# A change to a kernel

A Trainium2 kernel in raw Bass for eight cores. Each change is traced through the code before it is run; then its result is given, and at the end why.

## The inputs

From the reference program:

~~~python
D_MODEL = 1024
BATCH = 16
SEQ = 256
DEPTH = 2
DEC_BATCH = 8
DEC_SEQ = 1024
GRID_W = 64
D_RNN = 1024
RNN_BLOCKS = 8
RNN_BW = D_RNN // RNN_BLOCKS
RG_C = 8.0
LRU_CONV_W = 4
LRU_PAD = (2, 1)
N_FOURIER_GROUPS = 4
FOURIER_GW = 128
D_FOURIER = N_FOURIER_GROUPS * FOURIER_GW
D_CONF = 512
CONF_CONV_W = 31
CONF_PAD = (15, 15)
D_SC = 512
SC_CONV_W = 3
SC_PAD = (1, 1)
N_BRANCH = 4
D_FF = 2816
FFN_CONV_W = 3
EPS = 1e-6
F32 = jnp.float32
D_IN = 2 * D_RNN + D_FOURIER + 2 * D_CONF + 3 * D_SC + N_BRANCH * D_MODEL
SPLIT_POINTS = (
    D_RNN,
    2 * D_RNN,
    2 * D_RNN + D_FOURIER,
    2 * D_RNN + D_FOURIER + 2 * D_CONF,
    2 * D_RNN + D_FOURIER + 2 * D_CONF + 3 * D_SC,
)
def setup_inputs(seed: int = 0) -> dict:
    key = jax.random.key(seed)
    ks = iter(jax.random.split(key, 40))
    nrm = lambda shape, s: jax.random.normal(next(ks), shape, F32) * s
    gain = lambda shape: 1.0 + 0.01 * jax.random.normal(next(ks), shape, F32)
    u = jax.random.uniform(next(ks), (DEPTH, 2, D_RNN), F32, 0.9, 0.999)
    a0 = u ** (1.0 / RG_C)
    lam = jnp.log(a0) - jnp.log1p(-a0)
    return {
        "x_prompt": nrm((BATCH, SEQ, D_MODEL), 1.0),
        "x_sample": nrm((DEC_BATCH, DEC_SEQ, D_MODEL), 1.0),
        "state_lru": nrm((DEC_BATCH, DEPTH, 2, D_RNN), 0.5),
        "c": nrm((DEC_BATCH, D_MODEL), 1.0),
        "c_ctx": nrm((D_MODEL,), 1.0),
        "norm1_g": gain((DEPTH, D_MODEL)),
        "norm2_g": gain((DEPTH, D_MODEL)),
        "w_mod": nrm((DEPTH, D_MODEL, 6 * D_MODEL), 0.5 * D_MODEL ** -0.5),
        "b_mod": nrm((DEPTH, 6 * D_MODEL), 0.01),
        "w_in": nrm((DEPTH, D_MODEL, D_IN), D_MODEL ** -0.5),
        "b_gate": nrm((DEPTH, N_BRANCH, D_MODEL), 0.01),
        "lru_conv_w": nrm((DEPTH, LRU_CONV_W, D_RNN), LRU_CONV_W ** -0.5),
        "lru_conv_b": nrm((DEPTH, D_RNN), 0.01),
        "lru_wa": nrm((DEPTH, 2, RNN_BLOCKS, RNN_BW, RNN_BW), RNN_BW ** -0.5),
        "lru_ba": nrm((DEPTH, 2, D_RNN), 0.01),
        "lru_wx": nrm((DEPTH, 2, RNN_BLOCKS, RNN_BW, RNN_BW), RNN_BW ** -0.5),
        "lru_bx": nrm((DEPTH, 2, D_RNN), 0.01),
        "lru_lam": lam,
        "lru_out": nrm((DEPTH, D_RNN, D_MODEL), D_RNN ** -0.5),
        "fourier_out": nrm((DEPTH, D_FOURIER, D_MODEL), D_FOURIER ** -0.5),
        "conf_dw_w": nrm((DEPTH, CONF_CONV_W, D_CONF), CONF_CONV_W ** -0.5),
        "conf_dw_b": nrm((DEPTH, D_CONF), 0.01),
        "conf_ln_g": gain((DEPTH, D_CONF)),
        "conf_ln_b": nrm((DEPTH, D_CONF), 0.01),
        "conf_out": nrm((DEPTH, D_CONF, D_MODEL), D_CONF ** -0.5),
        "sc_conv_w": nrm((DEPTH, SC_CONV_W, D_SC), SC_CONV_W ** -0.5),
        "sc_conv_b": nrm((DEPTH, D_SC), 0.01),
        "sc_out": nrm((DEPTH, D_SC, D_MODEL), D_SC ** -0.5),
        "w_o": nrm((DEPTH, D_MODEL, D_MODEL), D_MODEL ** -0.5),
        "ffn_up": nrm((DEPTH, D_MODEL, 2 * D_FF), D_MODEL ** -0.5),
        "ffn_conv_w": nrm((DEPTH, FFN_CONV_W, FFN_CONV_W, 2 * D_FF), 1.0 / FFN_CONV_W),
        "ffn_conv_b": nrm((DEPTH, 2 * D_FF), 0.01),
        "ffn_down": nrm((DEPTH, D_FF, D_MODEL), D_FF ** -0.5),
        "final_g": gain((D_MODEL,)),
    }
~~~

## The kernel

This version passes the check below. Parts that the changes do not touch are left out, as marked.

~~~python
import numpy as np
from contextlib import ExitStack
import concourse.bass as bass
import concourse.mybir as mybir
from concourse.bass_utils import run_bass_kernel_spmd
F32 = mybir.dt.float32
BF16 = mybir.dt.bfloat16
AF = mybir.ActivationFunctionType
ALU = mybir.AluOpType
D = 1024
DEPTH = 2
D_IN = 9216
# ... lines 13 to 41 left out
    def up(self, name, *key, by=1):
        sem = self.sem(name)
        self.count[name] += by
        self.now[(name,) + key] = self.count[name]
        return sem, by
# ... lines 47 to 53 left out
    def take(self, *key):
        i = self.n
        self.n += 1
        self.m.now[("turn", self.name) + key] = i
        self.m.now[("whose", self.name, i)] = key
        return i % self.size
    def slot(self, *key):
        return self.m.look(("turn", self.name) + key, 0) % self.size
    def free(self, mark, *key):
        self.m.now[("freed", self.name) + key] = mark
    def before(self, *key):
        i = self.m.look(("turn", self.name) + key, 0) - self.size
        return None if i < 0 else self.m.known[("freed", self.name) + self.m.known[("whose", self.name, i)]]
# ... lines 67 to 69 left out
    def wait_ge(self, mark):
        if mark is None:
            return
        sem, val = self.m.at(*mark)
        if self.seen.get(mark[0], 0) < val:
            self.seen[mark[0]] = val
            self.h.wait_ge(sem, val)
BLOCKS = (0, 1, 2)
CONF_GROUPS = [(0, 9), (9, 9), (18, 9), (27, 4)]
FFN_TAPS = [(kr, kc) for kr in range(3) for kc in range(3)]
UNITS = ("F", "B", "P")
def cols(b):
    return slice(512 * b, 512 * b + 512)
def seqs(b, ap):
    return ap.rearrange("p (s l) -> p s l", s=2) if b == 0 else ap
def rows(b, ap):
    return ap.rearrange("p (s l) -> p s l", s=2) if b == 0 else ap.rearrange("p (r c) -> p r c", c=64)
def window(pad, pl, pr, b, k):
    wd = pl + 256 + pr
    if b == 0:
        return pad[:, 0:2 * wd].rearrange("p (s w) -> p s w", s=2)[:, :, k:k + 256]
    o = 2 * wd + 512 * (b - 1) + k
    return pad[:, o:o + 512]
# ... lines 93 to 106 left out
def fillers(l):
    out = []
    for g in range(5):
        if g < 4:
            out += [("zf", g, b, 8) for b in BLOCKS]
        if g:
            out.append(("st2p", g - 1, 0, 4))
# ... lines 114 to 135 stand in the diff
    return out
SHARES = [shares(l) for l in range(DEPTH)]
# ... lines 138 to 140 left out
def program(known):
# ... lines 142 to 168 left out
    with ExitStack() as ctx:
        def sb(name, shape, dt):
            return ctx.enter_context(nc.sbuf_tensor(name, list(shape), dt))
        M = Marks(nc, ctx, known)
        hT = sb("hT", [128, 8, 1536], BF16)
        X = sb("X", [128, 12288], F32)
# ... lines 175 to 183 left out
        consts = sb("consts", [128, 8], F32)
# ... lines 185 to 190 left out
        small = sb("small", [128, 64], F32)
        ps = ctx.enter_context(nc.psum_tensor("ps", [128, 8, 512], F32))
# ... lines 193 to 198 left out
        act1 = amb(0, 12288).rearrange("p (c t) -> p c t", c=8)
# ... lines 200 to 205 left out
        x32 = amf(49152, 1536)
        xb = amb(55296, 1536)
# ... lines 208 to 217 left out
        cpad = [amb(61504 + 3264 * i, 1626) for i in range(4)]
        cdg = [amb(74560 + 2304 * i, 128 * n).rearrange("p (k n) -> p k n", k=n) for i, (_, n) in enumerate(CONF_GROUPS)]
        tgs = [amf(82560 + 2048 * i, 512) for i in range(3)]
        uc = X[:, 0:6144].rearrange("p (c t) -> p c t", c=4)
# ... lines 222 to 230 left out
        ffact = amb(0, 33792).rearrange("p (c t) -> p c t", c=22)
        fpad = [amb(67584 + 3408 * i, 1704) for i in range(4)]
        gas = [amf(81216 + 2048 * i, 512) for i in range(4)]
        PL4 = Ring(M, "psl", 4)
        PF4 = Ring(M, "psf", 4)
        WS = Ring(M, "ws", 4)
# ... lines 237 to 245 left out
        def bankL(*key):
            return PL4.slot(*key)
        def bankF(*key):
            return 4 + PF4.slot(*key)
        def pcol(l, name, a=0, n=None):
            o, c = PL[name]
            return pp[:, l, o + a:o + a + (c - a if n is None else n)]
# ... lines 253 to 261 left out
        def half(slot):
            return slot[:, :, :].rearrange("p a b -> p (a b)").rearrange("p (k n) -> p k n", k=16)
# ... lines 264 to 313 left out
        def pe_program(h):
            w = Waits(h, M)
            def take_l(*key):
                i = PL4.take(*key)
                w.wait_ge(PL4.before(*key))
                return i
# ... lines 320 to 323 left out
            def weights(*name):
                s = WS.slot(*name)
                w.wait_ge(("ws%d" % s,) + name)
                return wsl[s]
# ... lines 328 to 337 left out
            def ones(l, n, b, tiles):
                w.wait_ge(("ones",))
                for c in tiles:
                    i_ = take_f("nrm", l, n, b) if c == 0 else bankF("nrm", l, n, b)
                    w.wait_ge(("sq", l, n, b, c))
                    h.matmul(ps[:, i_, :], lhsT=onesb[:, :], rhs=sqs[n][SQ.slot(l, n, b, c)], start=c == 0,
                             stop=c == 7).then_inc(*M.up("one", l, n, b, c))
                    SQ.free(("one", l, n, b, c), l, n, b, c)
# ... lines 346 to 361 left out
            def gelu_zg(l, g):
                ws = weights(l, "in", g)
                for b in BLOCKS:
                    for jj in range(4):
# ... lines 366 to 372 stand in the diff
                w.wait_ge(("wx%d" % s, l, c))
                for b in BLOCKS:
                    proj(ps[:, take_f("zx", l, c, b), :], wxs[s], 0, l, 1, b).then_inc(*M.up("zx_ps", l, c, b))
                WX.free(("zx_ps", l, c, 2), l, c)
            def lru_conv(l, c):
                dg = dgs[DG.slot("lru", l, c)]
                w.wait_ge(("dg", "lru", l, c))
                for b in (1, 2, 0):
                    w.wait_ge(("lru_pad", l, c, b if b == 0 else 2))
                    i_ = take_l("xc", l, c, b)
# ... lines 383 to 448 left out
            def in_tile(l, g, name, c, b):
                ws = weights(l, "in", g)
                proj(ps[:, take_f(name, l, c, b), :], ws, c, l, 1, b).then_inc(*M.up(name + "_ps", l, c, b))
                if (c, b) == (3, 2):
                    WS.free((name + "_ps", l, c, b), l, "in", g)
            def branch_out(l, br):
                for hh in range(2):
                    wo, nk = (weights(l, "lruout", hh), 8) if br == 0 else (wide(weights(l, "out", br)), 4)
                    ws = weights(l, "in", 10 + 2 * br + hh)
                    for mq in range(4):
                        m = 4 * hh + mq
# ... lines 460 to 466 stand in the diff
                                    lhs, rhs = wo[:, k, mq * 128:(mq + 1) * 128], act1[:, k, cols(b)]
                                else:
                                    w.wait_ge((("yf", l, k, b), ("yc", l, k, b), ("yd", l, k, b))[br - 1])
# ... lines 470 to 489 stand in the diff
                    w.wait_ge(("ucb", l, b, c))
# ... lines 491 to 495 left out
            def short_conv(l):
                w.wait_ge(("dg", "sc", l))
# ... lines 498 to 506 stand in the diff
                i_ = take_l("wo", l, m, b)
                for k in range(8):
                    w.wait_ge(("merged", l, 2, k, b))
                    i = h.matmul(ps[:, i_, :], lhsT=ws[:, k, mq * 128:(mq + 1) * 128], rhs=merged[:, k, cols(b)],
# ... lines 511 to 537 stand in the diff
                dg = dgs[DG.slot("ff", l, q)]
# ... lines 539 to 541 left out
                bs = [rows(b, ps[:, take_l("cv", l, q, r, b), :]) for r in range(4)]
# ... lines 543 to 547 left out
            def ffn_up_conv(l):
                for q in range(12):
# ... lines 550 to 560 left out
                        ffn_conv(l, q - 1, 2)
# ... lines 562 to 622 stand in the diff
                branch_out(l, 2)
# ... lines 624 to 630 stand in the diff
                for c in tiles:
                    s = SQ.take(l, n, b, c)
                    w.wait_ge(SQ.before(l, n, b, c))
                    w.wait_ge(x_before(l, n, c, b))
                    h.activation(out=sqs[n][s], in_=xT[:, c, cols(b)], func=AF.Square).then_inc(*M.up("sq", l, n, b, c))
            def root(l, n, b):
                w.wait_ge(("one", l, n, b, 7))
                w.wait_ge(("consts",))
                if b:
                    w.wait_ge(("xn", l, n, 7, b - 1))
# ... lines 641 to 661 stand in the diff
                if c:
                    w.wait_ge(("lru_ps", l, c - 1, "P", 1))
# ... lines 664 to 680 stand in the diff
                        i_ = bankL("gate", l, c, u, gate, 0)
                        w.wait_ge(("lru_ps", l, c, u, gate))
                        for d in range(2):
                            if c > 1:
                                w.wait_ge(("h", l, c - 2, u, d, 1) if gate == 0 else ("ya", l, c - 2, 0))
                            h.activation(out=out[2 * (c % 2) + d], in_=ps[:, i_ + d, :], func=AF.Tanh,
                                         bias=dcol(l, bias, d * 8 + c, 1), scale=0.5
# ... lines 688 to 720 left out
            def filler(l, f):
# ... lines 722 to 729 left out
                elif name in ("st2p", "st2"):
# ... lines 731 to 734 left out
                    PF4.free(("yf", l, g, b), "yf", l, g, b)
                elif name == "zb":
                    w.wait_ge(("cpadz", l, "conf"))
                    w.wait_ge(("zb_ps", l, g, b))
# ... lines 739 to 759 stand in the diff
                for c in range(4):
                    w.wait_ge(("uc", l, c, b))
                    h.activation(out=ucb[c], in_=uc[:, c, cols(b)], func=AF.Copy).then_inc(*M.up("ucb", l, b, c))
                    h.activation(out=ucq[c], in_=uc[:, c, cols(b)], func=AF.Square).then_inc(*M.up("ucq", l, b, c))
            def conf_mean(l, b):
                w.wait_ge(("stat_ps", l, b))
                h.activation(out=mean[b], in_=ps[:, bankL("mean", l, b), :], func=AF.Copy,
                             scale=1.0 / 512).then_inc(*M.up("mean", l, b))
                PL4.free(("mean", l, b), "mean", l, b)
            def conf_std(l, b):
                w.wait_ge(("var", l, b))
                h.activation(out=var[b], in_=var[b], func=AF.Sqrt, bias=ceps, scale=1.0).then_inc(*M.up("std", l, b))
            def conf_silu(l, b):
                for c in range(4):
                    w.wait_ge(("yc_n", l, c, b))
# ... lines 775 to 783 stand in the diff
                                     func=AF.Copy).then_inc(*M.up("cx_c", l, c, b))
                        PF4.free(("cx_c", l, c, b), "zc", l, c, b)
            def short_conv(l, b):
                for c in range(4):
                    s = SC.take(l, c, b)
                    w.wait_ge(SC.before(l, c, b))
                    w.wait_ge(("sc_ps", l, b))
                    h.activation(out=sct[s], in_=ps[:, bankL("sc", l, c, b), :], func=AF.Identity,
                                 bias=pcol(l, "sc_conv_b", c, 1)).then_inc(*M.up("sc", l, c, b))
# ... lines 793 to 832 left out
            for l in range(DEPTH):
                if l:
                    w.wait_ge(("softplus", l - 1, 8))
                h.activation(out=small[:, 0:16], in_=pcol(l, "lru_lam"), func=AF.Exp,
                             scale=-1.0).then_inc(*M.up("explam", l))
            w.wait_ge(("pg",))
            for ci in range(2):
                h.activation(out=scond[:, :, ci], in_=pg[:, 8 + 8 * ci:16 + 8 * ci],
# ... lines 841 to 856 stand in the diff
                w.wait_ge(("dpl",))
                lru_x(l, 0)
                for c in range(8):
                    for s, u in enumerate(UNITS):
                        lru_unit(l, c, u)
# ... lines 862 to 879 stand in the diff
                    conf_std(l, b)
                for m in range(8):
                    gates(l, 1, m)
# ... lines 883 to 886 left out
                    short_conv(l, b)
# ... lines 888 to 911 stand in the diff
                w.wait_ge(("mod_ps", l, g))
                w.wait_ge(("pp",))
                h.tensor_tensor(out=modT[:, l, :, 4 * g:4 * g + 4],
                                in0=ps[:, bankF("mod", l, g), 0:8].rearrange("p (j n) -> p n j", n=2),
                                in1=pcol(l, "b_mod", 4 * g, 4).unsqueeze(1).to_broadcast([128, 2, 4]),
                                op=ALU.add).then_inc(*M.up("mod", l, g))
                PF4.free(("mod", l, g), "mod", l, g)
            def derive(l, n):
                w.wait_ge(("mod", l, 3 if n == 1 else 9))
# ... lines 921 to 925 left out
            def derive_gate(l):
                w.wait_ge(("mod", l, 5))
# ... lines 928 to 930 left out
                i.then_inc(*M.up("der_g", l))
# ... lines 932 to 940 stand in the diff
                                               in1=rms[n], op0=ALU.mult, op1=ALU.mult).then_inc(*M.up("xn", l, n, c, b))
                        continue
                    s = TM.take(l, n, b, c)
                    w.wait_ge(TM.before(l, n, b, c))
                    h.tensor_tensor(out=tms[n][s], in0=xT[:, c, cols(b)], in1=rms[n],
                                    op=ALU.mult).then_inc(*M.up("xn", l, n, c, b))
            def pad_x(l, c):
                w.wait_ge(("lru_padz", l))
                if c:
                    w.wait_ge(("xc_ps", l, c - 1, 0))
                for b in BLOCKS:
                    w.wait_ge(("zx_ps", l, c, b))
                    h.tensor_copy(out=window(lru_pad, 2, 1, b, 2), in_=seqs(b, ps[:, bankF("zx", l, c, b), :])
                                  ).then_inc(*M.up("lru_pad", l, c, b))
# ... lines 955 to 960 left out
                    h.scalar_tensor_tensor(out=i, in0=i, scalar=1.0, in1=x32[:, 0:512] if u == "P" else x32[:, 512:1536],
                                           op0=ALU.add, op1=ALU.mult).then_inc(*M.up("ix", l, c, u, d))
# ... lines 963 to 999 left out
            def filler(l, f):
# ... lines 1001 to 1012 left out
                elif name == "za":
# ... lines 1014 to 1016 left out
                    h.scalar_tensor_tensor(out=p, in0=p, scalar=1.0, in1=seqs(b, ps[:, bankF("za", l, g, b), :]),
                                           op0=ALU.add, op1=ALU.mult).then_inc(*M.up("glu", l, g, b))
                    PF4.free(("glu", l, g, b), "za", l, g, b)
            def branch_out(l, n, br, m):
                for b in BLOCKS:
# ... lines 1022 to 1032 stand in the diff
                                           op1=ALU.mult).then_inc(*M.up("gated", l, br, m, b))
                    PL4.free(("gated", l, br, m, b), "y", l, br, m, b)
                    w.wait_ge(("gated", l, br, m, b))
                    w.wait_ge(("first", l, m, b) if n == 0 else ("merged", l, n - 1, m, b))
                    h.tensor_tensor(out=merged[:, m, cols(b)], in0=merged[:, m, cols(b)], in1=tg,
                                    op=ALU.add).then_inc(*M.up("merged", l, n, m, b))
                    TG.free(("merged", l, n, m, b), l, br, m, b)
            def conf_var(l, b):
                w.wait_ge(("mean", l, b))
                h.tensor_tensor(out=var[b], in0=mean[b], in1=mean[b], op=ALU.mult).then_inc(*M.up("mean2", l, b))
                w.wait_ge(("mean2", l, b))
                h.scalar_tensor_tensor(out=var[b], in0=ps[:, bankL("msq", l, b), :], scalar=1.0 / 512, in1=var[b],
                                       op0=ALU.mult, op1=ALU.subtract).then_inc(*M.up("var", l, b))
                PL4.free(("var", l, b), "msq", l, b)
# ... lines 1047 to 1055 left out
            def sc_pads(l, c):
                for b in BLOCKS:
                    p = window(cpad[c], 1, 1, b, 1)
                    w.wait_ge(("cx_c", l, c, b))
                    w.wait_ge(("zs_ps", l, c, b))
                    h.tensor_tensor(out=p, in0=p, in1=seqs(b, ps[:, bankF("zs", l, c, b), :]),
                                    op=ALU.mult).then_inc(*M.up("cx", l, c, b))
                    PF4.free(("cx", l, c, b), "zs", l, c, b)
# ... lines 1064 to 1067 left out
                    h.tensor_tensor(out=yd[:, c, cols(b)], in0=sct[SC.slot(l, c, b)], in1=ps[:, bankF("zd", l, c, b), :],
                                    op=ALU.mult).then_inc(*M.up("yd", l, c, b))
                    PF4.free(("yd", l, c, b), "zd", l, c, b)
                    SC.free(("yd", l, c, b), l, c, b)
            def residual(l, m, b):
                w.wait_ge(("wo_ps", l, m, b))
                w.wait_ge(("der_g", l))
                w.wait_ge(("x%d" % b, "re", l))
                h.scalar_tensor_tensor(out=xT[:, m, cols(b)], in0=ps[:, bankL("wo", l, m, b), :],
                                       scalar=dercol(l, b, 16 + m), in1=xT[:, m, cols(b)], op0=ALU.mult,
                                       op1=ALU.add).then_inc(*M.up("x_mid", l, m, b))
                PL4.free(("x_mid", l, m, b), "wo", l, m, b)
# ... lines 1080 to 1088 left out
                    h.tensor_copy(out=grid(fpad[p], b, 1, 1), in_=rows(b, ps[:, bankF("up", l, q, p, b), :])
                                  ).then_inc(*M.up("ff_pad1", l, q, p, b))
# ... lines 1091 to 1123 left out
                h.scalar_tensor_tensor(out=xT[:, m, cols(b)], in0=ps[:, bankL("down", l, m, b), :],
                                       scalar=mcol(l, b, 5, m), in1=xT[:, m, cols(b)], op0=ALU.mult,
                                       op1=ALU.add).then_inc(*M.up("x_out", l, m, b))
# ... lines 1127 to 1150 left out
            h.tensor_copy(out=consts[:, 5:6], in_=consts[:, 1:2]).then_inc(*M.up("dpl"))
# ... lines 1152 to 1158 left out
            for b in BLOCKS:
                inverse(0, 1, b)
# ... lines 1161 to 1177 stand in the diff
                    if s:
                        lru_sum(l, 7, 1 if s == 1 else 0)
                    for f in tail[s * len(tail) // 3:(s + 1) * len(tail) // 3]:
                        filler(l, f)
                if l == 0:
                    derive_gate(0)
                    derive(0, 2)
                for m in range(8):
                    branch_out(l, -1, 0, m)
                for c in range(4):
                    sc_pads(l, c)
                for b in BLOCKS:
                    conf_var(l, b)
                for m in range(8):
                    branch_out(l, 0, 1, m)
                    for part in (2 * m, 2 * m + 1):
# ... lines 1194 to 1198 left out
                    short_conv(l, b)
# ... lines 1200 to 1224 stand in the diff
        def pool_program(h):
            w = Waits(h, M)
            queued = [0]
            def load(n=1):
# ... lines 1229 to 1286 left out
            for l in range(DEPTH):
# ... lines 1288 to 1297 left out
                load(2)
                lru_diag(l, 1)
                for c in range(8):
# ... lines 1301 to 1307 stand in the diff
                w.wait_ge(DG.before("sc", l))
                diag4(dgs[dg], pcol(l, "sc_conv_w").rearrange("p (k a) -> p k a", a=4), 3).then_inc(*M.up("dg", "sc", l))
                load(4)
                w.wait_ge(("uc_ps", l, 2))
# ... lines 1312 to 1317 left out
                load(3)
                load(3)
                w.wait_ge(("merged", l, 2, 7, 2))
                for p in range(4):
# ... lines 1322 to 1330 stand in the diff
                    load(2 if l == 0 else 1)
                if l == 0:
                    load()
                    w.wait_ge(("ffact", l, 21, 2))
                    lru_weights(1, 0)
                load(6)
        def sp_program(h):
# ... lines 1338 to 1341 left out
            src = [xP.rearrange("(c p) t -> p c t", p=128)] + [
# ... lines 1343 to 1348 stand in the diff
                for b in BLOCKS:
                    h.dma_start(out=xT[:, :, cols(b)], in_=src[b] if l == 0 else xkeep[b]
                                ).then_inc(*M.up("x%d" % b, "re", l, by=16))
                if l == 0:
                    for b in BLOCKS:
                        w.wait_ge(("x_out", 0, 7, b))
                        h.dma_start(out=xkeep[b], in_=xT[:, :, cols(b)]).then_inc(*M.up("keep%d" % b, by=16))
# ... lines 1356 to 1453 left out
~~~

## The check

Each version is built for the chip and then run in the instruction-level simulator with its race detector on. The run must end, and the outputs must be finite and agree with the reference within bounds. A version can fail by a data race, a semaphore race, a deadlock, NaN or inf, wrong values, a read of memory that it has not written, or a refusal by the build. The simulator fills memory that was never written with NaN and refuses most reads of bytes that still belong to an earlier tile. The race detector takes semaphore waits and drains, with what follows from them, as order. Queue order serves between TensorE's matmuls and transposes, except in the row-tile case below; on another engine it does not order a compute instruction's write after an earlier compute instruction's read, whatever the distance. It also counts as data races, when nothing orders them, two engines on one PSUM bank and 32-partition quadrant, reads included; two matmuls from different row tiles of one tiling mode into one bank and quadrant; and two Pool instructions in which different Q7 cores both read or both write the same 16 partitions, the cores being counted from each operand's start partition. A wait on an engine's compute instruction covers its earlier compute instructions. Most reads of SBUF or PSUM bytes last written under another tensor's name are refused, padding included.

## Change 1, to the kernel above

~~~diff
--- before.py
+++ after.py
@@ -114,22 +114,23 @@
         if g < 4:
             out += [("st1", g, b, 2) for b in BLOCKS]
     if l == 0:
-        out += [("mod", g, 0, 4) for g in range(4, 12)]
+        out += [("mod", g, 0, 3) for g in range(4, 12)]
     out += [("st2", g, hh, 16) for hh in range(2) for g in range(4)]
     out += [("zb", c, b, 8) for c in range(4) for b in BLOCKS]
     out += [("za", c, b, 8) for c in range(4) for b in BLOCKS]
     return out
 TAIL = 14
+PLACES = (8, 8, 10, 10, 10)
 def shares(l):
     todo = fillers(l)
     todo, tail = todo[:-TAIL], todo[-TAIL:]
     total = sum(f[3] for f in todo)
-    out, done, n = {}, 0, 0
+    out, done, room = {}, 0, 0
     for c in range(8):
-        for s in range(3):
-            n += 1
+        for s, n in enumerate(PLACES):
+            room += n
             out[c, s] = []
-            while todo and done < total * n / 24:
+            while todo and done < total * room / (8 * sum(PLACES)):
                 out[c, s].append(todo.pop(0))
                 done += out[c, s][-1][3]
     out["tail"] = todo + tail
@@ -366,7 +367,9 @@
                         c = 4 * (g - 2) + jj
                         proj(ps[:, take_f("zg", l, c, b), :], ws, jj, l, 1, b).then_inc(*M.up("zg_ps", l, c, b))
                         if g == 2 and b == 0 and jj == 0 and l:
-                            ones(l, 1, 2, (6, 7))
+                            ones(l, 1, 2, range(4, 8))
+                    if g == 2 and b < 2 and l == 0:
+                        ones(0, 1, b + 1, range(8))
                 WS.free(("zg_ps", l, c, b), l, "in", g)
             def zx(l, c):
                 s = WX.slot(l, c)
@@ -460,7 +463,10 @@
                         for b in BLOCKS:
                             proj(ps[:, take_f("g", l, br, m, b), :], ws, mq, l, 1, b
                                  ).then_inc(*M.up("gate_ps", l, br, m, b))
-                            i_ = take_l("y", l, br, m, b)
+                            if br == 0:
+                                conf_taps(l, 4 * (3 * m + b), 4 * (3 * m + b) + 2)
+                            i_ = 4 + PF4.take("y", l, br, m, b) if br == 0 else PL4.take("y", l, br, m, b)
+                            w.wait_ge(PF4.before("y", l, br, m, b) if br == 0 else PL4.before("y", l, br, m, b))
                             for k in range(nk):
                                 if br == 0:
                                     w.wait_ge(("ya", l, k, min(b, 1)))
@@ -470,20 +476,27 @@
                                     lhs, rhs = wo[:, k, m * 128:(m + 1) * 128], (yf, yc, yd)[br - 1][:, k, cols(b)]
                                 i = h.matmul(ps[:, i_, :], lhsT=lhs, rhs=rhs, start=k == 0, stop=k == nk - 1)
                             i.then_inc(*M.up("y_ps", l, br, m, b))
+                            if br == 0:
+                                conf_taps(l, 4 * (3 * m + b) + 2, 4 * (3 * m + b) + 4)
                     WS.free(("gate_ps", l, br, m, b), l, "in", 10 + 2 * br + hh)
                     if br == 0:
                         WS.free(("y_ps", l, br, m, b), l, "lruout", hh)
                 if br:
                     WS.free(("y_ps", l, br, m, b), l, "out", br)
-            def conf_conv(l):
-                for b in BLOCKS:
-                    w.wait_ge(("glu", l, 3, 0 if b == 0 else 2))
-                    bs = [seqs(b, ps[:, take_l("uc", l, c, b), :]) for c in range(4)]
-                    for gi, (k0, n) in enumerate(CONF_GROUPS):
-                        w.wait_ge(("conf_dg", l, gi))
-                        i = conv(bs, cdg[gi], lambda p, k: window(cpad[p], 15, 15, b, k), range(k0, k0 + n),
-                                 k0 == 0, k0 + n == 31)
-                    i.then_inc(*M.up("uc_ps", l, b))
+            def conf_taps(l, n0, n1):
+                for n in range(n0, min(n1, 93)):
+                    b, k = divmod(n, 31)
+                    if k == 0:
+                        w.wait_ge(("glu", l, 3, 0 if b == 0 else 2))
+                        for c in range(4):
+                            take_l("uc", l, c, b)
+                    bs = [seqs(b, ps[:, bankL("uc", l, c, b), :]) for c in range(4)]
+                    gi = min(k // 9, 3)
+                    w.wait_ge(("conf_dg", l, gi))
+                    i = conv(bs, cdg[gi][:, k - 9 * gi:k - 9 * gi + 1, :],
+                             lambda p, k_: window(cpad[p], 15, 15, b, k_), (k,), k == 0, k == 30)
+                    if k == 30:
+                        i.then_inc(*M.up("uc_ps", l, b))
             def conf_stats(l, b):
                 bm, bq = take_l("mean", l, b), take_l("msq", l, b)
                 for c in range(4):
@@ -498,9 +511,11 @@
                 for b in BLOCKS:
                     w.wait_ge(("cx", l, 3, 0 if b == 0 else 2))
                     bs = [seqs(b, ps[:, take_l("sc", l, c, b), :]) for c in range(4)]
+                    for c in range(2):
+                        in_tile(l, 8, "zd", c, b)
                     conv(bs, dgs[DG.slot("sc", l)], lambda p, k: window(cpad[p], 1, 1, b, k),
                          range(3)).then_inc(*M.up("sc_ps", l, b))
-                    for c in range(4):
+                    for c in range(2, 4):
                         in_tile(l, 8, "zd", c, b)
                 DG.free(("sc_ps", l, 2), "sc", l)
             def out_tile(l, ws, mq, m, b):
@@ -511,27 +526,20 @@
                                  start=k == 0, stop=k == 7)
                 i.then_inc(*M.up("wo_ps", l, m, b))
             def out_proj(l):
-                ws = weights(l, "wo", 0)
-                for m in range(4):
-                    for b in BLOCKS:
-                        out_tile(l, ws, m, m, b)
-                WS.free(("wo_ps", l, 3, 2), l, "wo", 0)
-                ws = weights(l, "wo", 1)
-                for b in BLOCKS:
-                    for m in range(4, 8):
-                        out_tile(l, ws, m - 4, m, b)
-                        if b == 0 and m == 5:
-                            for b_ in BLOCKS:
-                                ones(l, 2, b_, range(4))
-                        if b and m == 5:
-                            ones(l, 2, b - 1, range(4, 8))
-                WS.free(("wo_ps", l, 7, 2), l, "wo", 1)
+                ws = [weights(l, "wo", hh) for hh in range(2)]
+                for b in BLOCKS:
+                    for m in range(8):
+                        out_tile(l, ws[m // 4], m % 4, m, b)
+                        if b and m == 1:
+                            ones(l, 2, b - 1, range(8))
+                for hh in range(2):
+                    WS.free(("wo_ps", l, 7, 2), l, "wo", hh)
             def up(l, q, b, ps_):
                 ws = weights(l, "up", q)
                 for p in ps_:
                     proj(ps[:, take_f("up", l, q, p, b), :], ws, p, l, 2, b).then_inc(*M.up("up_ps", l, q, p, b))
-                    if q == 0 and b == 0 and p == 0:
-                        ones(l, 2, 2, range(4, 8))
+                    if q == 0 and b == 0 and p == 1:
+                        ones(l, 2, 2, range(8))
                 if b == 2:
                     WS.free(("up_ps", l, q, 3, b), l, "up", q)
             def ffn_conv(l, q, b):
@@ -562,61 +570,78 @@
                     if q < 11:
                         up(l, q, 1, range(4))
                         up(l, q, 2, range(4))
+            def down_tile(l, da, db, m, b):
+                i_ = take_l("down", l, m, b)
+                for k in range(22):
+                    w.wait_ge(("ffact", l, k, b))
+                    if k < 16:
+                        lhs = da[:, k, 128 * (m % 2):128 * (m % 2) + 128]
+                    else:
+                        lhs = db[:, k - 16, 128 * (m % 4):128 * (m % 4) + 128]
+                    i = h.matmul(ps[:, i_, :], lhsT=lhs, rhs=ffact[:, k, cols(b)], start=k == 0, stop=k == 21)
+                i.then_inc(*M.up("down_ps", l, m, b))
             def ffn_down_proj(l):
                 n = 1 if l == 0 else 3
-                ln = l + 1 if l == 0 else l
-                for q in range(4):
-                    da, db = half(weights(l, "downA", q)), weights(l, "downB", q // 2)
-                    for m, b in ([(m, b) for m in (2 * q, 2 * q + 1) for b in BLOCKS] if q < 3 else
-                                 [(m, b) for b in BLOCKS for m in (6, 7)]):
-                        i_ = take_l("down", l, m, b)
-                        for k in range(22):
-                            w.wait_ge(("ffact", l, k, b))
-                            if k < 16:
-                                lhs = da[:, k, 128 * (m % 2):128 * (m % 2) + 128]
-                            else:
-                                lhs = db[:, k - 16, 128 * (m % 4):128 * (m % 4) + 128]
-                            i = h.matmul(ps[:, i_, :], lhsT=lhs, rhs=ffact[:, k, cols(b)], start=k == 0, stop=k == 21)
-                        i.then_inc(*M.up("down_ps", l, m, b))
-                        if q and (m, b) == (2 * q, 0):
-                            for c in (2 * q - 2, 2 * q - 1):
+                for q in range(2):
+                    da, db = half(weights(l, "downA", q)), weights(l, "downB", 0)
+                    for m in (2 * q, 2 * q + 1):
+                        for b in BLOCKS:
+                            down_tile(l, da, db, m, b)
+                            if (m, b) == (2, 1):
+                                for c in range(2):
+                                    for b_ in BLOCKS:
+                                        ones(1, n, b_, (c,))
+                    WS.free(("down_ps", l, m, b), l, "downA", q)
+                WS.free(("down_ps", l, m, b), l, "downB", 0)
+                da, db = [half(weights(l, "downA", 2))], weights(l, "downB", 1)
+                for b in BLOCKS:
+                    for m in range(4, 8):
+                        if len(da) < 2 and m == 6:
+                            da.append(half(weights(l, "downA", 3)))
+                        down_tile(l, da[m // 6], db, m, b)
+                        if (m, b) == (4, 0):
+                            for c in range(2, 4):
                                 for b_ in BLOCKS:
-                                    ones(ln, n, b_, (c,))
-                        if q == 3 and m == 6 and b:
-                            ones(ln, n, b - 1, (6, 7))
-                    WS.free(("down_ps", l, m, b), l, "downA", q)
-                    if q % 2:
-                        WS.free(("down_ps", l, m, b), l, "downB", q // 2)
+                                    ones(1, n, b_, (c,))
+                        if m == 4 and b:
+                            ones(1, n, b - 1, range(4, 8))
+                for q in (2, 3):
+                    WS.free(("down_ps", l, 7, 2), l, "downA", q)
+                WS.free(("down_ps", l, 7, 2), l, "downB", 1)
             ones(0, 1, 0, range(8))
             for g in range(4):
                 mod_group(0, g)
-            ones(0, 1, 1, range(8))
-            ones(0, 1, 2, range(8))
             for l in range(DEPTH):
                 gelu_zg(l, 2)
                 zx(l, 0)
                 gelu_zg(l, 3)
                 lru_conv(l, 0)
+                zx(l, 1)
                 for c in range(8):
                     for s, u in enumerate(UNITS):
                         lru_unit(l, c, u)
-                        if s == 0 and c < 7:
-                            zx(l, c + 1)
+                        if s < 2:
+                            for f in SHARES[l][c, s]:
+                                filler(l, f)
+                    if c < 7:
+                        lru_conv(l, c + 1)
+                    for s in (2, 3, 4):
                         for f in SHARES[l][c, s]:
                             filler(l, f)
-                    if c < 7:
-                        lru_conv(l, c + 1)
+                    if c < 6:
+                        zx(l, c + 2)
                 for f in SHARES[l]["tail"]:
                     filler(l, f)
                 branch_out(l, 0)
-                conf_conv(l)
+                conf_stats(l, 0)
                 for g, name in ((9, "zc"), (7, "zs")):
                     for c in range(4):
                         for b in BLOCKS:
                             in_tile(l, g, name, c, b)
-                        if c:
-                            if name == "zs":
-                                conf_stats(l, c - 1)
+                        if (c, name) == (1, "zc"):
+                            conf_stats(l, 1)
+                        if (c, name) == (0, "zs"):
+                            conf_stats(l, 2)
                 branch_out(l, 1)
                 short_conv(l)
                 branch_out(l, 3)
@@ -624,7 +649,7 @@
                 out_proj(l)
                 ffn_up_conv(l)
                 ffn_down_proj(l)
-            ones(1, 3, 2, (6, 7))
+            ones(1, 3, 2, range(4, 8))
         def act_program(h):
             w = Waits(h, M)
             def squares(l, n, b, tiles):
@@ -641,21 +666,20 @@
                 h.activation(out=rms[n], in_=ps[:, bankF("nrm", l, n, b), :], func=AF.Sqrt, bias=ceps,
                              scale=1.0 / D).then_inc(*M.up("rms", l, n, b))
                 PF4.free(("rms", l, n, b), "nrm", l, n, b)
-            def scaled(l, n, b):
-                for c in range(8):
+            def scaled(l, n, b, tiles=range(8)):
+                for c in tiles:
                     w.wait_ge(("xn", l, n, c, b))
                     w.wait_ge(("der", l, n))
                     h.activation(out=hT[:, c, cols(b)], in_=tms[n][TM.slot(l, n, b, c)], func=AF.Identity,
                                  bias=mcol(l, b, 3 * (n - 1), c), scale=dercol(l, b, 8 * (n - 1) + c)
                                  ).then_inc(*M.up("hT", l, n, c, b))
                     TM.free(("hT", l, n, c, b), l, n, b, c)
-            def gelu_zg(l, g):
-                for b in BLOCKS:
-                    for c in range(4 * g - 8, 4 * g - 4):
-                        w.wait_ge(("zg_ps", l, c, b))
-                        h.activation(out=act1[:, c, cols(b)], in_=ps[:, bankF("zg", l, c, b), :],
-                                     func=AF.Gelu).then_inc(*M.up("zg", l, c, b))
-                        PF4.free(("zg", l, c, b), "zg", l, c, b)
+            def gelu_zg(l, g, b):
+                for c in range(4 * g - 8, 4 * g - 4):
+                    w.wait_ge(("zg_ps", l, c, b))
+                    h.activation(out=act1[:, c, cols(b)], in_=ps[:, bankF("zg", l, c, b), :],
+                                 func=AF.Gelu).then_inc(*M.up("zg", l, c, b))
+                    PF4.free(("zg", l, c, b), "zg", l, c, b)
             def lru_x(l, c):
                 bias = pcol(l, "lru_conv_b", c, 1)
                 i_ = bankL("xc", l, c, 1)
@@ -664,17 +688,18 @@
                 w.wait_ge(("xc_ps", l, c, 2))
                 h.activation(out=xb[:, 512:1536], in_=ps[:, i_:i_ + 2, :].rearrange("p a t -> p (a t)"), func=AF.Identity,
                              bias=bias).then_inc(*M.up("xb", l, c, 1))
-                w.wait_ge(("xc_ps", l, c, 0))
-                h.activation(out=xb[:, 0:512], in_=ps[:, bankL("xc", l, c, 0), :], func=AF.Identity,
-                             bias=bias).then_inc(*M.up("xb", l, c, 0))
                 if c:
                     w.wait_ge(("ix", l, c - 1, "P", 1))
                 h.activation(out=x32[:, 512:1536], in_=ps[:, i_:i_ + 2, :].rearrange("p a t -> p (a t)"),
                              func=AF.Identity, bias=bias).then_inc(*M.up("x32", l, c, 1))
+                w.wait_ge(("xc_ps", l, c, 0))
+                h.activation(out=xb[:, 0:512], in_=ps[:, bankL("xc", l, c, 0), :], func=AF.Identity,
+                             bias=bias).then_inc(*M.up("xb", l, c, 0))
                 h.activation(out=x32[:, 0:512], in_=ps[:, bankL("xc", l, c, 0), :], func=AF.Identity,
                              bias=bias).then_inc(*M.up("x32", l, c, 0))
                 for b in range(4):
-                    PL4.free(("x32", l, c, 0), "xc", l, c, b)
+                    PL4.free(("x32", l, c, 1 if b in (1, 2) else 0), "xc", l, c, b)
+                h.activation(out=small[:, 48:49], in_=consts[:, 0:1], func=AF.Tanh)
             def lru_unit(l, c, u):
                 if u == "P":
                     for gate, out, bias in ((0, aP, "hba"), (1, iP, "hbx")):
@@ -739,21 +764,20 @@
                     h.activation(out=window(cpad[g], 15, 15, b, 15), in_=seqs(b, ps[:, bankF("zb", l, g, b), :]),
                                  func=AF.Tanh, scale=0.5).then_inc(*M.up("glu_s", l, g, b))
                     PF4.free(("glu_s", l, g, b), "zb", l, g, b)
-            def gates(l, br, m):
-                for b in BLOCKS:
+            def gates(l, br, m, blocks=BLOCKS):
+                for b in blocks:
                     s = TG.take(l, br, m, b)
                     w.wait_ge(("gate_ps", l, br, m, b))
                     w.wait_ge(TG.before(l, br, m, b))
                     h.activation(out=tgs[s], in_=ps[:, bankF("g", l, br, m, b), :], func=AF.Tanh,
                                  bias=dcol(l, "hbg", br * 8 + m, 1), scale=0.5).then_inc(*M.up("gate", l, br, m, b))
                     PF4.free(("gate", l, br, m, b), "g", l, br, m, b)
-            def conf_uc(l):
-                for b in BLOCKS:
-                    for c in range(4):
-                        w.wait_ge(("uc_ps", l, b))
-                        h.activation(out=uc[:, c, cols(b)], in_=ps[:, bankL("uc", l, c, b), :], func=AF.Identity,
-                                     bias=pcol(l, "conf_dw_b", c, 1), scale=0.5).then_inc(*M.up("uc", l, c, b))
-                        PL4.free(("uc", l, c, b), "uc", l, c, b)
+            def conf_uc(l, b):
+                for c in range(4):
+                    w.wait_ge(("uc_ps", l, b))
+                    h.activation(out=uc[:, c, cols(b)], in_=ps[:, bankL("uc", l, c, b), :], func=AF.Identity,
+                                 bias=pcol(l, "conf_dw_b", c, 1), scale=0.5).then_inc(*M.up("uc", l, c, b))
+                    PL4.free(("uc", l, c, b), "uc", l, c, b)
             def conf_squares(l, b):
                 if b:
                     w.wait_ge(("stat_ps", l, b - 1))
@@ -775,9 +799,9 @@
                     h.activation(out=yc[:, c, cols(b)], in_=uc[:, c, cols(b)], func=AF.Silu,
                                  bias=pcol(l, "conf_ln_b", c, 1), scale=pcol(l, "conf_ln_g", c, 1)
                                  ).then_inc(*M.up("yc", l, c, b))
-            def sc_pads(l):
+            def sc_pads(l, tiles):
                 w.wait_ge(("cpadz", l, "sc"))
-                for c in range(4):
+                for c in tiles:
                     for b in BLOCKS:
                         w.wait_ge(("zc_ps", l, c, b))
                         h.activation(out=window(cpad[c], 1, 1, b, 1), in_=seqs(b, ps[:, bankF("zc", l, c, b), :]),
@@ -841,16 +865,22 @@
                              func=AF.Silu).then_inc(*M.up("scond", ci))
             squares(0, 1, 0, range(8))
             root(0, 1, 0)
+            scaled(0, 1, 0)
             squares(0, 1, 1, range(8))
-            scaled(0, 1, 0)
+            gelu_zg(0, 2, 0)
             root(0, 1, 1)
+            scaled(0, 1, 1)
             squares(0, 1, 2, range(8))
-            scaled(0, 1, 1)
+            gelu_zg(0, 2, 1)
             root(0, 1, 2)
             scaled(0, 1, 2)
+            gelu_zg(0, 2, 2)
             for l in range(DEPTH):
-                gelu_zg(l, 2)
-                gelu_zg(l, 3)
+                for b in BLOCKS:
+                    if l:
+                        gelu_zg(l, 2, b)
+                for b in BLOCKS:
+                    gelu_zg(l, 3, b)
                 if l:
                     for b in BLOCKS:
                         w.wait_ge(("keep%d" % b,))
@@ -862,18 +892,26 @@
                         for f in SHARES[l][c, s]:
                             filler(l, f)
                     lru_roots(l, c)
+                    for f in SHARES[l][c, 3]:
+                        filler(l, f)
                     if c < 7:
                         lru_x(l, c + 1)
+                    for f in SHARES[l][c, 4]:
+                        filler(l, f)
                 for f in SHARES[l]["tail"]:
                     filler(l, f)
                 for m in range(8):
-                    gates(l, 0, m)
-                conf_uc(l)
-                conf_squares(l, 0)
-                sc_pads(l)
+                    for b in BLOCKS:
+                        gates(l, 0, m, (b,))
+                        if (3 * m + b) % 8 == 7:
+                            conf_uc(l, (3 * m + b) // 8)
+                        if 3 * m + b == 7:
+                            conf_squares(l, 0)
                 conf_squares(l, 1)
+                sc_pads(l, (0, 1))
                 conf_mean(l, 0)
                 conf_squares(l, 2)
+                sc_pads(l, (2, 3))
                 conf_mean(l, 1)
                 conf_mean(l, 2)
                 for b in BLOCKS:
@@ -888,24 +926,25 @@
                 for br in (3, 2):
                     for m in range(8):
                         gates(l, br, m)
-                for b in BLOCKS:
-                    squares(l, 2, b, range(0, 4))
-                for b in BLOCKS:
-                    squares(l, 2, b, range(4, 8))
-                    root(l, 2, b)
-                    if b < 2:
-                        scaled(l, 2, b)
+                squares(l, 2, 0, range(8))
+                for b in (1, 2):
+                    root(l, 2, b - 1)
+                    squares(l, 2, b, range(4))
+                    scaled(l, 2, b - 1, range(4))
+                    squares(l, 2, b, (4, 5))
+                    scaled(l, 2, b - 1, range(4, 8))
+                    squares(l, 2, b, (6, 7))
+                root(l, 2, 2)
                 ffn(l)
-                ln, n = (1, 1) if l == 0 else (1, 3)
-                for q in range(3):
-                    for c in (2 * q, 2 * q + 1):
-                        for b in BLOCKS:
-                            squares(ln, n, b, (c,))
-                for b in BLOCKS:
-                    squares(ln, n, b, (6, 7))
-                    root(ln, n, b)
+                n = 1 if l == 0 else 3
+                for c in range(4):
+                    for b in BLOCKS:
+                        squares(1, n, b, (c,))
+                for b in BLOCKS:
+                    squares(1, n, b, range(4, 8))
+                    root(1, n, b)
                     if n == 1:
-                        scaled(ln, n, b)
+                        scaled(1, n, b)
         def dve_program(h):
             w = Waits(h, M)
             def mod_add(l, g):
@@ -932,9 +971,9 @@
             def inverse(l, n, b):
                 w.wait_ge(("rms", l, n, b))
                 h.reciprocal(out=rms[n], in_=rms[n]).then_inc(*M.up("rstd", l, n, b))
-            def normed(l, n, b):
+            def normed(l, n, b, tiles=range(8)):
                 w.wait_ge(("rstd", l, n, b))
-                for c in range(8):
+                for c in tiles:
                     if n == 3:
                         w.wait_ge(("pg",))
                         h.scalar_tensor_tensor(out=xT[:, c, cols(b)], in0=xT[:, c, cols(b)], scalar=pg[:, c:c + 1],
@@ -1022,11 +1061,11 @@
                     tg = tgs[TG.slot(l, br, m, b)]
                     w.wait_ge(("gate", l, br, m, b))
                     w.wait_ge(("y_ps", l, br, m, b))
-                    y = ps[:, bankL("y", l, br, m, b), :]
+                    y = ps[:, bankF("y", l, br, m, b) if br == 0 else bankL("y", l, br, m, b), :]
                     if br == 0:
                         h.scalar_tensor_tensor(out=merged[:, m, cols(b)], in0=tg, scalar=1.0, in1=y,
                                                op0=ALU.add, op1=ALU.mult).then_inc(*M.up("first", l, m, b))
-                        PL4.free(("first", l, m, b), "y", l, br, m, b)
+                        PF4.free(("first", l, m, b), "y", l, br, m, b)
                         TG.free(("first", l, m, b), l, br, m, b)
                         continue
                     h.scalar_tensor_tensor(out=tg, in0=tg, scalar=1.0, in1=y, op0=ALU.add,
@@ -1161,17 +1200,28 @@
                 normed(0, 1, b)
             for l in range(DEPTH):
                 pad_x(l, 0)
+                pad_x(l, 1)
                 for c in range(8):
-                    for s, u in enumerate(UNITS):
+                    for s in (0, 1):
                         if c:
-                            scan(l, c - 1, u)
-                        gate_in(l, c, u)
-                        if s == 0 and c < 7:
-                            pad_x(l, c + 1)
-                        if s and c:
-                            lru_sum(l, c - 1, 1 if s == 1 else 0)
+                            scan(l, c - 1, UNITS[s])
+                        gate_in(l, c, UNITS[s])
                         for f in SHARES[l][c, s]:
                             filler(l, f)
+                    gate_in(l, c, "P")
+                    for f in SHARES[l][c, 2]:
+                        filler(l, f)
+                    if c:
+                        lru_sum(l, c - 1, 1)
+                        scan(l, c - 1, "P")
+                    for f in SHARES[l][c, 3]:
+                        filler(l, f)
+                    if c:
+                        lru_sum(l, c - 1, 0)
+                    for f in SHARES[l][c, 4]:
+                        filler(l, f)
+                    if c < 6:
+                        pad_x(l, c + 2)
                 tail = SHARES[l]["tail"]
                 for s, u in enumerate(UNITS):
                     scan(l, 7, u)
@@ -1200,25 +1250,26 @@
                 for n, br in ((1, 3), (2, 2)):
                     for m in range(8):
                         branch_out(l, n, br, m)
-                for m in range(4):
-                    for b in BLOCKS:
+                for m in range(8):
+                    residual(l, m, 0)
+                for b in (1, 2):
+                    for m in range(8):
                         residual(l, m, b)
-                for b in BLOCKS:
-                    for m in range(4, 8):
-                        residual(l, m, b)
-                    inverse(l, 2, b)
-                    if b < 2:
-                        normed(l, 2, b)
+                        if m == 1:
+                            inverse(l, 2, b - 1)
+                        if m in (3, 5):
+                            normed(l, 2, b - 1, range(2 * m - 6, 2 * m - 2))
+                inverse(l, 2, 2)
                 ffn(l)
                 if l == 0:
                     derive_gate(1)
                     derive(1, 1)
                     derive(1, 2)
-                for m in range(6):
+                for m in range(4):
                     for b in BLOCKS:
                         down_add(l, m, b)
                 for b in BLOCKS:
-                    for m in (6, 7):
+                    for m in range(4, 8):
                         down_add(l, m, b)
                     inverse(1, 1 if l == 0 else 3, b)
                     normed(1, 1 if l == 0 else 3, b)
@@ -1301,7 +1352,7 @@
                     if 0 < c < 7:
                         lru_weights(l, c + 1)
                         lru_diag(l, c + 1)
-                    for s in range(3):
+                    for s in range(5):
                         released(l, SHARES[l][c, s])
                 released(l, SHARES[l]["tail"])
                 dg = DG.take("sc", l)
@@ -1322,9 +1373,8 @@
                     i = zero(grid_borders(fpad[p]))
                 i.then_inc(*M.up("fpadz", l))
                 ff_diag(l, 0)
-                load()
                 ff_diag(l, 1)
-                load()
+                load(2)
                 for q in range(11):
                     if 0 < q < 10:
                         ff_diag(l, q + 1)
@@ -1343,6 +1393,7 @@
                 xS.rearrange("(c p) t -> p c t", p=128)[:, :, 512 * t:512 * t + 512] for t in range(2)]
             for b in BLOCKS:
                 h.dma_start(out=xT[:, :, cols(b)], in_=src[b]).then_inc(*M.up("x%d" % b, "in", by=16))
+                w.wait_ge(("x%d" % b, "in"))
             for l in range(DEPTH):
                 w.wait_ge(("yc", l, 3, 2))
                 w.wait_ge(("yd", l, 3, 2))
~~~

### Trace

1. Hunks in order.
- Fillers: "mod" weight 4 to 3; five unequal places per c.
- PE `gelu_zg`: ones(1,1,2) takes tiles 4..7; at l == 0, `ones(0, 1, b + 1, range(8))` sits between zg blocks (psf banks, SQ ring).
- `branch_out`: branch 0's y moves from psl to psf, and `conf_taps` goes around it.
- `conf_conv` becomes `conf_taps` (psl, cpad, cdg).
- `short_conv`: two zd tiles come before the conv.
- `out_proj`: block order, both wo slots held; ones(l,2) is whole per block. `up`: ones at p == 1.
- `ffn_down_proj`: new order; A2, A3 and B1 held together.
- PE main: zx runs two ahead; lru_conv moves; `conf_stats` 0, 1, 2 move to after branch 0, after zc c=1 and after zs c=0.
- ACT: `scaled` and `gates` are split; gelu per block; lru_x reordered, plus a Tanh into small[:, 48:49]; conf_uc, conf_squares and sc_pads are interleaved.
- DVE: normed split; y's bank; pad_x two ahead; LRU order; residual and down_add order.
- Pool: five places; load(2) after ff_diag 1. SP: a wait after each x load.

2. Start of layer 0. psf takes: nrm(b0)=0, mod 0..3 = 1..4, zg c0..3 b0 = 5..8, nrm(b1)=9. Take 9 needs take 5, freed by `PF4.free(("zg", l, c, b), "zg", l, c, b)` in ACT's gelu_zg(0,2,0), and ACT reaches that only after `squares(0, 1, 1, range(8))`. Do those squares need nrm(b1)? Square c needs the SQ slot of index 8 + c - size. With 8 or more slots only ones(0,1,0) must be done; with fewer, ACT and PE would block each other. SQ's size is in left-out lines, so this stays open and carries no weight in the verdict.

3. `conf_taps` and the psl banks. Iteration j = 3m+b runs taps 4j..4j+3, so j = 0 to 23 covers 0..95, cut at 93. At j = 0, tap 0 takes four psl banks. At j = 7, tap 30 ends block 0 with `uc_ps`, and tap 31 takes four banks again, which needs `("uc", l, c, 0)`. ACT runs `conf_uc(l, 0)` after gate 7, and gate_ps 7 was issued before that iteration's taps. At j = 15, tap 61 ends block 1 and tap 62 needs conf_uc(l,1), which follows gate 15. At j = 23, tap 92 ends block 2. No cycle here.

4. The y move. psf alternates g and y. A take of y at j reuses y of j-2, freed by DVE's `PF4.free(("first", l, m, b), "y", ...)`; g at j reuses g of j-2, freed by ACT's gate. DVE reads `bankF` when br == 0, so take, read and free agree on the ring. The remaining branches keep psl in all three places.

5. X reuse. `uc = X[:, 0:6144]` is now written from j = 7 on. Are LRU reads of X still outstanding? `uc_ps` b0 comes at tap 30, and PE has by then waited on `("ya", l, k, min(b, 1))` for all k and both values, in j = 0 and 1. ACT's `w.wait_ge(("uc_ps", l, b))` inherits that order. Where ucb and ucq lie is left out, so their earlier write at j = 7 cannot be placed.

6. Statistics banks, by the ring. After branch 0 the last four psl takes are uc c0..c3 of b2; call them n..n+3. zc and zs use `take_f`, so the next psl takes come only from `bm, bq = take_l("mean", l, b), take_l("msq", l, b)`:
- mean0 = n+4, msq0 = n+5, needing uc c0 and c1 freed.
- mean1 = n+6, msq1 = n+7, needing uc c2 and c3 freed.
- mean2 = n+8, needing mean0 freed; msq2 = n+9, needing msq0 freed.
uc b2 is freed by conf_uc(l,2) after gate 23. mean0 is freed by ACT's `conf_mean(l, 0)`. msq0 is freed by DVE's `PL4.free(("var", l, b), "msq", l, b)` in conf_var(l, 0).

7. Where does PE ask for msq2? The new lines are `if (c, name) == (0, "zs"): conf_stats(l, 2)`. So PE has issued zc c0..3 and zs c0 b0..2, and not zs c1..3. It waits for `("var", l, 0)` before going on. Removed was `if name == "zs": conf_stats(l, c - 1)` under `if c:`, which placed conf_stats(l,2) after zs c=3, all twelve zs tiles having been issued.

8. Where does DVE reach conf_var(l, 0)? The printed DVE order, which no hunk touches, is `for m in range(8): branch_out(l, -1, 0, m)`, then `for c in range(4): sc_pads(l, c)`, then `for b in BLOCKS: conf_var(l, b)`. DVE's sc_pads does `w.wait_ge(("zs_ps", l, c, b))` for every c and b. c = 0 passes, since zs c0 is out. At c = 1, b = 0 it waits for zs_ps(0,1,0), which PE issues after conf_stats(0,2).

9. Can anything else break that? ACT can go through conf_squares(1), sc_pads(0,1), conf_mean(0), conf_squares(2), sc_pads(2,3) and conf_mean(1): zc is all issued, and stat_ps 0 and 1 are reached. Then conf_mean(2) waits for stat_ps 2. No ACT instruction increments `var` or `zs_ps`. Does PE's `Waits.seen` already cover var? No: `var` first rises in conf_var(0,0). PE issues in program order; the reordering the Trainium skill's tensor-engine page describes is only a weight load pulled ahead, not a later matmul passing a blocked wait. So PE waits for var(0,0), DVE waits for zs_ps(0,1,0), and each stands behind the other's wait, already in layer 0.

10. Remaining places, briefly.
- short_conv: the wait for sc_ps moves two zd tiles later on psf; those banks come from zs, freed by DVE's sc_pads.
- out_proj: wo(b+1, 0) reuses the bank of wo(b, 4), freed by residual(b, 4). DVE first does normed(b-1, 0..3), fed by root(b-1), whose ones PE issued after tile (b, 1). Closed.
- Down: the tile after ones(c 2,3) has its squares fed by down_add m < 4, all banked earlier. A3 needs an older slot, free after m = 3. The load order is left out.
- `small[:, 48:49]`: one [128,1] Tanh output; no printed line reads it.

11. Weighing. Step 8's cycle lies in printed lines and holds on every schedule, since only semaphore waits and program order form it. Step 2's possible cycle would be the same kind of failure. No certain race or wrong value was found before that point, though the places of ucb and ucq are unseen. The forecast is a hang in layer 0, PE at msq2's bank and DVE at the zs pads.

Verdict before the run: it deadlocks (chance of passing: 3 in 100).

### Result

The version deadlocked.

~~~text
DeadlockException: Deadlock detected!
simulate(): machine quiescent with 5 timeline(s) still parked — deadlock:
  Core 0: PE waits for DVE, DVE waits for PE.
  Core 0: PE is stuck at I-3945 (EventSemaphore, just before kernel.py:504): var (Sem154) is 0 and must be >= 1. DVE I-26223 (TensorScalarPtr, kernel.py:1083) would add 1, but comes 29 instructions after I-26194, where DVE is stuck; 5 more instructions would add to it.
  Core 0: DVE is stuck at I-26194 (EventSemaphore, just before kernel.py:1100): zs_ps (Sem152) is 3 and must be >= 4. PE I-3970 (Matmult, kernel.py:350) would add 1, but comes 25 instructions after I-3945, where PE is stuck; 20 more instructions would add to it.
  Core 0: SP is stuck at I-29458 (EventSemaphore, just before kernel.py:1401): yc (Sem161) is 0 and must be >= 12. ACT I-23285 (Activation, kernel.py:799) would add 1, but comes 45 instructions after I-23240, where ACT is stuck; 23 more instructions would add to it.
  Core 0: ACT is stuck at I-23240 (EventSemaphore, just before kernel.py:790): stat_ps (Sem149) is 2 and must be >= 3. PE I-3961 (Matmult, kernel.py:507) would add 1, but comes 16 instructions after I-3945, where PE is stuck; 3 more instructions would add to it.
  Core 0: PL is stuck at I-29103 (EventSemaphore, just before kernel.py:1287): zs_ps (Sem152) is 3 and must be >= 12. PE I-3970 (Matmult, kernel.py:350) would add 1, but comes 25 instructions after I-3945, where PE is stuck; 20 more instructions would add to it.
~~~

## Trying a fix

Steps 7 to 9 found this cycle. PE's I-3945 needs `var` at 1 for msq2's bank; DVE's I-26194 needs `zs_ps` at 4, the tile for c = 1. Only the early `conf_stats(l, 2)` is at fault, so it moves behind the last zs tile.

~~~diff
--- before.py
+++ after.py
@@ -641,5 +641,5 @@
                         if (c, name) == (1, "zc"):
                             conf_stats(l, 1)
-                        if (c, name) == (0, "zs"):
+                        if (c, name) == (3, "zs"):
                             conf_stats(l, 2)
                 branch_out(l, 1)
~~~

All twelve zs tiles are issued before PE asks for var(0). ACT can finish `sc_pads` with stat_ps 0 and 1, so DVE leaves the zs pads, runs `conf_var(l, 0)` and frees msq2's bank. The patch adds no new wait. The risk is a second fault behind the hang: the early places of ucb and ucq, or the new orders of out_proj and the down projection. Their printed waits close, but ring sizes and buffer places are unseen. Chance of passing: 66 in 100.

The patched version passed the check.

The run confirms that the early `conf_stats(l, 2)` was the fault: all cores end, and the outputs agree with the reference. The patched version was not run on a chip. It cures the cycle and adds no wait. It gives up the early third statistics call, which stands behind all zs tiles again. DVE's `conf_var(l, 0)` ahead of its `sc_pads` loop is another place to mend.

## Why change 1 failed

The deciding rule is the code's ring and program order: a take on the four-slot psl ring waits for whoever frees the slot four takes back, and that engine must get there without a tile that PE issues later. In the earlier kernel the same DVE order was harmless, because `conf_stats(l, c - 1)` for c = 3 came after all twelve zs tiles. A chip would hang too: per the Trainium skill's overview and its page on debugging hangs, engines meet only through semaphores, and an unsatisfiable set of waits hangs.

The trace in hindsight. Steps 6 to 8 decided it, and step 9 holds: ACT is stuck too, at the third block's statistics, and cannot break the cycle.

One statement is false, beside the verdict. Step 10 says that short_conv's zd banks on psf come from zs, freed by DVE's sc_pads. `branch_out(l, 1)` stands between the zs tiles and `short_conv(l)`, and its `take_f("g", l, br, m, b)` uses psf, so the first four zd tiles reuse the banks of branch 1's last four g tiles, which ACT's `gates` frees.

Step 2 rested on SQ's size, in left-out lines; the run got past that point in layer 0, so that doubt is settled. Step 5 left the place of ucb and ucq open, also in left-out lines; the failing run stops soon after, and the patched version keeps the same j = 7 write and passes the simulator with its race detector on.

To carry over. When a change issues a producer's ring take earlier among other tiles, find which engine frees the slot being reused, and check that this engine's printed order does not first wait, directly or through a third engine, for anything the producer issues only after that take.
